# A change to a kernel

A Trainium2 kernel in Tile. Each change is traced through the code before it is run; then its result is given, and at the end why.

## The inputs

From the reference program:

~~~python
D_MODEL = 1024
BATCH = 1
SEQ = 512
DEPTH = 1
CTX_LEN = 256
GRID_W = 64
FOURIER_W = 512
FOURIER_GROUPS = 8
RWKV_W = D_MODEL - FOURIER_W
HEAD = 64
N_HEADS = RWKV_W // HEAD
N_DIR = 2
DECAY_RANK = 64
ICLR_RANK = 64
GATE_RANK = 128
D_FF = 2816
RWKV_PROJ_W = 3 * RWKV_W + N_DIR * DECAY_RANK + N_DIR * ICLR_RANK + GATE_RANK
PROJ_W = FOURIER_W + RWKV_PROJ_W
NORM_EPS = 1e-6
GN_EPS = 64e-5
KK_EPS = 1e-12
N_HEADS_2 = 8
HEAD_DIM = 64
D_ATT = N_HEADS_2 * HEAD_DIM
WIN_ROWS_MAX = 8
WIN_COLS = 16
D_CONV = 512
CONV_WIDTH = 31
N_GROUPS = 4
EXPERTS_PER_GROUP = 8
N_EXPERTS = N_GROUPS * EXPERTS_PER_GROUP
TOP_K_IN_GROUP = 2
D_EXPERT = 512
MOE_BLOCK = 128
NEG_INF = -1e30
Q0 = 0
K0 = Q0 + D_ATT
V0 = K0 + D_ATT
GLU0 = V0 + D_ATT
GA0 = GLU0 + 2 * D_CONV
GB0 = GA0 + D_MODEL
D_IN = GB0 + D_MODEL
_drawn_inputs = setup_inputs
def setup_inputs(seed=0):
    out = dict(first_inputs(seed))
    for name, value in second_inputs(seed + 1).items():
        if name != "x":
            out[name + "_2"] = value
    return out
def setup_inputs(seed=0):
    import zlib
    import numpy as np
    out = dict(_drawn_inputs(seed))
    spreads = {}
    factors = {'ctx': 3.136,
     'c_ctx': 5.579,
     'norm1_g': 2.714,
     'norm2_g': 3.098,
     'decay_w2': 8.0,
     'iclr_a2': 5.759,
     'k_k': 8.0,
     'k_a': 5.389,
     'gn_g': 8.0,
     'gn_b': 8.0,
     'fourier_g': 4.579,
     'ffn_conv_b': 6.745,
     'ctx_2': 3.907,
     'b_mod_2': 6.845,
     'norm_mix_2': 8.0,
     'rpb_2': 8.0,
     'conv_b_2': 8.0,
     'conv_ln_g_2': 8.0,
     'conv_ln_b_2': 8.0,
     'norm_ffn_2': 4.977,
     'b_router_group_2': 8.0,
     'b_router_expert_2': 8.0,
     'final_norm_2': 2.832}
    for name, (base, spread) in spreads.items():
        noise = np.random.default_rng([zlib.crc32(name.encode()), seed]).standard_normal(out[name].shape)
        drawn = base * np.exp(spread * noise) if base else spread * noise
        out[name] = jnp.asarray(drawn.astype(out[name].dtype))
    for name, factor in factors.items():
        out[name] = (out[name] * factor).astype(out[name].dtype)
    return out
~~~

## The kernel

This version passes the check below. Parts that the changes do not touch are left out, as marked.

~~~python
import math
from contextlib import ExitStack
import numpy as np
import concourse.bass as bass
import concourse.tile as tile
from concourse import mybir
from concourse._compat import with_exitstack
F32 = mybir.dt.float32
F32R = mybir.dt.float32r
BF16 = mybir.dt.bfloat16
I32 = mybir.dt.int32
AF = mybir.ActivationFunctionType
OP = mybir.AluOpType
AX = mybir.AxisListType
PSUM = bass.MemoryType.PSUM
ENG = mybir.EngineType
D = 1024
T = 512
TC = 256
# ... lines 20 to 45 left out
        st = (i < t) if d == 0 else (i > t)
# ... lines 47 to 51 left out
    same = lambda s: (i[:, None] // s) == (i[None, :] // s)
# ... lines 53 to 63 left out
def _dft():
    k = np.arange(64)
    ang = 2 * np.pi * ((k[:, None] * k[None, :]) % 64) / 64
    C, S = np.cos(ang), np.sin(ang)
    cs = np.zeros((128, 4, 128))
    for g in range(2):
        gs = slice(64 * g, 64 * g + 64)
# ... lines 71 to 81 left out
    for var, J in enumerate((0, 1, 3)):
# ... lines 83 to 88 left out
    row = lambda a: np.tile(np.asarray(a, np.float32)[None, :], (128, 1))
# ... lines 90 to 114 left out
    taps = lambda w: np.concatenate([_cols(r) for r in np.asarray(w).reshape(-1, np.asarray(w).shape[-1])], axis=1)
# ... lines 116 to 123 left out
_VEC_N = dict(c=8, c_ctx=8, c_2=8, c_ctx_2=8, ada_b=48, b_mod_2=48, norm1_g=8, norm2_g=8, final_g=8, norm_mix_2=8,
              norm_ffn_2=8, final_norm_2=8, decay_w0=8, iclr_a0=8, k_k=4, k_a=4, r_k=4, gn_g=4, gn_b=4, fourier_g=4,
              ffn_conv_b=44, conv_b_2=4, conv_ln_g_2=4, conv_ln_b_2=4, rwkv_conv_w=36, ffn_conv_w=396, conv_w_2=124)
# ... lines 127 to 136 left out
def tile_kernel(ctx, tc, I, out, dump=None, stop=99):
    nc = tc.nc
    pe, dve, act, pool, sp = nc.tensor, nc.vector, nc.scalar, nc.gpsimd, nc.sync
    dump = dump or (lambda n, a: None)
    cst = ctx.enter_context(tc.tile_pool(name="cst", bufs=1))
    ps = ctx.enter_context(tc.tile_pool(name="ps", bufs=1, space=PSUM))
    opened = {}
    def opn(name, side=None):
        p = tc.tile_pool(name=name, bufs=1, side=side, reuse_waits="tile")
        opened[name] = p
        return p.__enter__()
    def cls(*names):
        for n in names or list(opened)[::-1]:
            opened.pop(n).__exit__(None, None, None)
    def bank(tag, bufs, shape=(128, 512)):
        return ps.tile(list(shape), F32, tag=tag, bufs=bufs, name=tag)
    RIGHT = "right"
# ... lines 154 to 160 left out
    def V(n, i=None):
        o, w = _VEC_OFF[n]
        return VT[:, o:o + w] if i is None else VT[:, o + i:o + i + 1]
    ident = C("ident")
    ones32 = cst.tile([128, 32], F32, name="ones32")
    pool.memset(ones32, 1.0)
    sum32 = cst.tile([128, 32], F32, name="sum32")
    pool.memset(sum32, 1.0 / 32)
    bias_c = cst.tile([128, 4], F32, name="bias_c")
# ... lines 170 to 174 left out
    xT = ctx.enter_context(tc.tile_pool(name="xp", bufs=1, reuse_waits="tile")).tile([128, 8, T], F32, name="xT")
    xk = lambda k: xT[:, k, :]
    XIN = [2]
    def load_fm(pool_, src, ntok, dst):
        for tb in range(ntok // 128):
            xin = pool_.tile([128, D], F32, tag="xin", bufs=XIN[0], name="xin")
            sp.dma_start(xin, src[tb * 128:(tb + 1) * 128, :])
            for hf in range(2):
                p = bank("mm", 3)
                for k in range(4):
                    pe.transpose(p[:, k * 128:(k + 1) * 128], xin[:, (hf * 4 + k) * 128:(hf * 4 + k + 1) * 128], ident)
                dve.tensor_copy(dst[:, hf * 4:hf * 4 + 4, tb * 128:(tb + 1) * 128],
# ... lines 187 to 201 stand in the diff
        for j in range(nb):
            pe.matmul(pc[:, j:j + 1], s4[:, 128 * j:128 * j + 128], sum32[:, :1], start=True, stop=True)
        sr = pool_.tile([128, 2, 4], F32, tag="rs", bufs=2, name="rs")
        act.activation(sr[:, 0, :nb], pc[:, :nb], AF.Sqrt, scale=1.0 / dim, bias=bias_c[:, eps_col:eps_col + 1])
        dve.reciprocal(sr[:, 1, :nb], sr[:, 0, :nb])
        pb = bank(*tag)
        for j in range(nb):
            pe.matmul(pb[:, 128 * j:128 * j + 128], sr[:, 1, j:j + 1].to_broadcast([128, 128]), ident, start=True,
                      stop=True)
        return pb
    def head_sums(o, sq, nb):
        for b in range(nb):
            pe.matmul(o[:, b], sq[:, 128 * b:128 * b + 128], C("hind")[:, 0::16], start=True, stop=True)
    def head_bcast(o, rc, nb):
        for b in range(nb):
            for h in range(2):
                pe.matmul(o[64 * h:64 * h + 64, 128 * b:128 * b + 128], rc[:, b, h:h + 1].to_broadcast([128, 64]), ident,
                          start=True, stop=True, skip_group_check=True)
    def rsqrt_of(pool_, pk, nb, scale, eps_col):
        rc = pool_.tile([128, 2, nb, 2], F32, tag=f"rc{nb}", bufs=2, name="rc")
        act.activation(rc[:, 0], pk, AF.Sqrt, scale=scale, bias=bias_c[:, eps_col:eps_col + 1])
        dve.reciprocal(rc[:, 1], rc[:, 0])
        return rc[:, 1]
    def modulate(xk, scale, shift, hH, hL, eng):
        for k in range(8):
            act.activation(hH(k), xk(k), AF.Identity, scale=scale(k), bias=shift(k))
            dve.tensor_scalar(xk(k), xk(k), scale(k), shift(k), op0=OP.mult, op1=OP.add)
            eng(k).tensor_tensor(hL(k), xk(k), hH(k).bitcast(F32), op=OP.subtract)
    def normed(pool_, xk, yk, ntok, tag=("nrm", 1)):
# ... lines 231 to 244 stand in the diff
            self.have = {}
            self.parts, self.pbufs = pool_, 2
        def fetch(self, b):
            w = min(self.blk, self.src.shape[1] - b * self.blk)
            raw = self.pool.tile([128, self.kt, self.blk], F32, tag="wraw", bufs=self.bufs, name="wraw")
            self.last = self.eng.dma_start(raw[:, :, :w], self.src[:, b * self.blk:b * self.blk + w].rearrange(
                "(k p) n -> p k n", p=128))
            return raw
        def get(self, m):
            if m in self.have:
                return self.have[m]
            per = self.blk // 128
            if m // per not in self.have.setdefault("raw", {}):
                self.have["raw"] = {m // per: self.fetch(m // per)}
            raw = self.have["raw"][m // per][:, :, (m % per) * 128:(m % per) * 128 + 128]
            H = self.parts.tile([128, self.kt, 128], F32R, tag="wH", bufs=self.pbufs, name="wH")
            L = self.parts.tile([128, self.kt, 128], F32R, tag="wL", bufs=self.pbufs, name="wL")
            act.activation(H, raw, AF.Copy)
            pool.tensor_tensor(L, raw, H.bitcast(F32), op=OP.subtract)
            return H, L
    def dense(o, wHL, k0, k1, hH, hL, start=True, stop=True, off=0):
        H, L = wHL
        n = k1 - k0
        for i, k in enumerate(range(k0, k1)):
            st, en = start and i == 0, stop and i == n - 1
            pe.matmul(o, H[:, k, :], hH(k), start=st, stop=False)
            pe.matmul(o, H[:, k, :], hL(k), start=False, stop=False)
            pe.matmul(o, L[:, k, :], hH(k), start=False, stop=en)
# ... lines 273 to 278 left out
    def mods_parts(pool_, b, r, ncol, eng=sp):
        W, bias = ((I["ada_w"], "ada_b"), (I["w_mod_2"], "b_mod_2"))[b]
        nj, nq, o = ncol // 4, ncol // 512, ncol // 128 * r
        pm = bank("nrm", 1)
        for k in range(8):
            w = pool_.tile([128, ncol], F32, tag="wmod", bufs=4 if ncol > 1024 else 2, name="wmod")
            eng.dma_start(w, W[128 * k:128 * k + 128, ncol * r:ncol * r + ncol])
            for j in range(4):
                pe.matmul(pm[32 * j:32 * j + 32, :nj], silu_c[:, b, k, :], w[:, nj * j:nj * j + nj],
                          start=k == 0, stop=k == 7, skip_group_check=True)
            yield
        sm = pool_.tile([128, nj], F32, tag="smod", bufs=1, name="smod")
        act.activation(sm[:, :nj], pm[:, :nj], AF.Copy)
        yield
        pt = bank("nrm", 1)
        for q in range(nq):
            pe.transpose(pt[:, 128 * q:128 * q + 128], sm[:, 128 * q:128 * q + 128], ident)
        for v in range(2):
            dve.tensor_tensor(MOD[:, b, v, o:o + 4 * nq].rearrange("p (j q) -> p q j", q=nq),
                              pt[:, :128 * nq].rearrange("p (q j m) -> p q j m", q=nq, j=4)[:, :, :, v],
                              V(bias)[:, o:o + 4 * nq].rearrange("p (j q) -> p q j", q=nq), op=OP.add)
        yield
    def mods(*a):
        for _ in mods_parts(*a):
# ... lines 303 to 311 left out
    def mvec(b, v, which, k):
        i = ("sh1", "sc1", "g1", "sh2", "sc2", "g2").index(which) * 8 + k
        return MOD[:, b, v, i:i + 1]
    SCL = cst.tile([128, 2, 2, 2, 8], F32, name="SCL")
    def scales(b, v, which, g):
        i = 8 if which == 0 else 32
        dve.scalar_tensor_tensor(SCL[:, b, v, which], MOD[:, b, v, i:i + 8], 1.0, V(g), op0=OP.add, op1=OP.mult)
# ... lines 319 to 323 left out
    W2 = fx.tile([128, 512], F32, name="W2")
    A2 = fx.tile([128, 512], F32, name="A2")
    half = fx.tile([128, 2, 8], F32, name="half")
# ... lines 327 to 336 left out
    hH = inr.tile([128, 8, T], F32R, name="hH")
    hL = inr.tile([128, 8, T], F32R, name="hL")
    ph1 = opn("ph1")
    cH = ph1.tile([128, 8, TC], F32R, name="cH")
    cL = ph1.tile([128, 8, TC], F32R, name="cL")
    ip = opn("ph0")
    cT = ip.tile([128, 8, TC], F32, name="cT")
    xn = ip.tile([128, 8, T], F32, name="xn")
    kh, kl = (lambda k: hH[:, k, :]), (lambda k: hL[:, k, :])
    ck, cl = (lambda k: cH[:, k, :]), (lambda k: cL[:, k, :])
    XIN[0] = 6
    load_fm(ip, I["ctx"], TC, cT)
    load_fm(ip, I["x"], T, xT)
    XIN[0] = 2
# ... lines 351 to 353 left out
    ws = Stream(inr, I["w_in"], 8, 128)
    ws.pbufs = 1
    ws.have[8] = ws.get(8)
# ... lines 357 to 364 left out
    def split(dstH, dstL, src):
        act.activation(dstH, src, AF.Copy)
        dve.tensor_tensor(dstL, src, dstH.bitcast(F32), op=OP.subtract)
    def conv3(y, x, n, i):
        cw = lambda tap: V("rwkv_conv_w", tap * 12 + i)
        act.activation(y, x, AF.Copy, scale=cw(1))
# ... lines 371 to 374 left out
    NT = T + TC
    cls("ph0")
    ph2 = opn("ph2")
    ws.parts, ws.pbufs = ph2, 2
# ... lines 379 to 386 left out
        pc = bank("ch", 2)[:, :TC]
# ... lines 388 to 411 left out
    sums = [joint(m) for m in (8, 9)]
# ... lines 413 to 418 left out
    for i in range(4):
        for b0, nb in ((0, 2), (2, 4)):
            pb = bank("inv", 2)[:, :128 * nb]
# ... lines 422 to 436 left out
    ws.parts, ws.pbufs = inr, 1
    def late():
        jobs = iter(range(2, 6))
        for i, m in enumerate((0, 1, 2, 3, 4, 5, 6, 7, 18)):
# ... lines 441 to 450 left out
            raw = inr.tile([128, T], F32, tag="st", bufs=2, name="st")
# ... lines 452 to 455 left out
            st = inr.tile([128, T], F32, tag="st", bufs=2, name="st")
# ... lines 457 to 465 left out
    SEG = {}
# ... lines 467 to 480 left out
            sp.dma_start(bass.AP(tensor=t[:].tensor, offset=t[:].offset, ap=[[PITCH, 16], [512, 8], [1, 512]]), z)
            sp.dma_start(t[:, 4096:], z[:16, :64])
            l.append(t)
    def diag(t):
        a = t[:]
# ... lines 486 to 492 stand in the diff
        t0 = TC + 128 * ls if lat else 128 * (s if d == 0 else 1 - s)
        tk = slice(t0, t0 + 128)
        def seg(pool_, nm, src, o):
            t = pool_.tile([128, 4, 128], F32, tag=nm, bufs=PB, name=nm)
            sp.dma_start(t, src[:, :, o:o + 128])
            return t
        Ks, KKs = seg(rx, "Ks", k_sp, t0), seg(rx, "KKs", kk_sp, t0)
        Rs = seg(rq2, "Rs", r_sp, t0 - TC) if lat else None
        sg = rx.tile([128, 4, 2, 65], F32, tag="sg", bufs=PB, name="sg")
        av = rx.tile([128, 4, 128], F32, tag="av", bufs=PB, name="av")
        for src, w, col in ((TW, W2, 0), (AD, A2, 1)):
# ... lines 504 to 507 left out
            for p in range(4):
                x = pp[:, 128 * p:128 * p + 128]
                o = av[:, p, :] if col else sg[:, p, :, 1:]
                act.activation(o, x if col else x.rearrange("p (c t) -> p c t", c=2), AF.Tanh, scale=0.5,
                               bias=half[:, col, 4 * d + p:4 * d + p + 1])
# ... lines 513 to 522 left out
        act.activation(Ef, sg, AF.Exp, scale=-sgn)
        act.activation(Eb, sg, AF.Exp, scale=sgn, bias=bias_c[:, 3:4])
        yield
        PC = rq.tile([128, 4, 2, 1], F32, tag=f"PC{d}", bufs=3, name="PC")
# ... lines 527 to 530 left out
        ch = lambda a: a.rearrange("p a (c t) -> p a c t", c=2)
# ... lines 532 to 593 left out
    def base(d):
# ... lines 595 to 597 left out
        W = rx.tile([64, 16, 16], F32, tag="Wt", bufs=2, name="Wt")
# ... lines 599 to 662 left out
    def chain(d, j):
# ... lines 664 to 700 left out
        if s >= 2:
            lc = (t0 - TC) // 64 + c
            py = ps2[:, 1]
            for p in range(4):
                for hs in heads:
                    pe.matmul(py[hs, p, :], GV[hs, p, hs], AR[hs, p, c, 1, :], start=True, stop=False,
                              skip_group_check=True)
                for h, hs in enumerate(heads):
                    pe.matmul(py[hs, p, :], UV[:, p, hs], Ar[:, p, h, :], start=False, stop=True,
                              skip_group_check=True)
# ... lines 711 to 724 left out
    def fourier_tables():
        cs = fp.tile([128, 512], F32, name="cs")
# ... lines 727 to 764 left out
    def w_out(pool_, src0, HL, g):
        ws = Stream(pool_, I["w_out"][src0:src0 + 512, :], 4, 128, 1 if g is None else 2)
        ws.pbufs = ws.bufs
        H, L = HL
        pick = (lambda a: a) if g is None else (lambda a: part(a, g))
        for m in range(8):
            p = bank(*(("nrm", 1) if g is None else ("mm", 3)))
            p = p if g is None else p[:, :256]
            dense(p, ws.get(m), 0, 4, lambda k: pick(H[:, k, :]), lambda k: pick(L[:, k, :]))
            x = pick(xT[:, m, :])
            dve.scalar_tensor_tensor(x, like(p, x), mvec(0, 0, "g1", m), x, op0=OP.mult, op1=OP.add)
            yield
    def fourier_out():
# ... lines 778 to 784 stand in the diff
            split(FH[:, m, :], FL[:, m, :], fy[:, m, :])
        dump("YHf", fy)
        yield
        yield from w_out(fo, 0, (FH, FL), None)
    def fillers():
        for m in range(4):
            yield from fourier(m)
# ... lines 792 to 802 stand in the diff
            return a.rearrange("p (a t) -> p a t", a=4)[:, sl]
        return a.rearrange("p q (a t) -> p q a t", a=4)[:, :, sl]
    def readout(g):
        def load(src, nm):
            t = sub.tile([128, 4, 2, 128], F32, tag=nm, bufs=1, name=nm)
            sp.dma_start(t, part(src, g))
# ... lines 809 to 864 left out
    def output(g):
        yield from readout(g)
        yield from w_out(wo, 512, (RH, RL), g)
    for s in range(-1, 6):
# ... lines 869 to 873 left out
        if s == 1:
            for _ in pace[0]:
                pass
            cls("inr")
            rq2 = opn("chp2", "right")
            YE = rq2.tile([128, 4, 2, 128], F32, name="YE")
            fy = opn("fyp", "right").tile([128, 4, T], F32, name="fy")
            fp = opn("fou", "right")
            cs, tab = fourier_tables()
            pace[:] = [fillers(), 0.0, PACE]
        if s == 5:
            for _ in pace[0]:
                pass
            cls("fhl", "fyp", "chx")
# ... lines 888 to 894 stand in the diff
        even, odd = [], []
        if s >= 0:
            for d in range(2):
                even += [chain(d, 2 * s), levels(d, 2 * s + 1)]
                odd.append(chain(d, 2 * s + 1))
        if s < 5:
            for d in range(2):
                even.append(ahead(d, s + 1))
                odd.append(invert(d, s + 1))
        together(*even)
# ... lines 905 to 996 stand in the diff
    sp.dma_start(WR, I["w_router"])
    CB = mc.tile([128, 36], F32, name="CB")
    sp.dma_start(CB, I["b_router"])
    PS = mc.tile([128, 2, 8], F32, name="PS")
    RB16 = mc.tile([128, 2, 128], BF16, name="RB16")
    pool.dma_start(RB16.rearrange("p a n -> p (a n)"), I["rank"])
    def rc(n):
# ... lines 1004 to 1014 stand in the diff
            pt = bank("inv", 2)
            pe.transpose(pt[:8, :128], a, ident)
            st = mc.tile([8, 128], F32, tag="st8", bufs=1, name="st8")
            act.activation(st, pt[:8, :128], AF.Copy)
            sp.dma_start(md[v], st)
            sp.dma_start(PS[:, v], md[v].rearrange("j q -> (j q)").rearrange("(p k) -> p k", k=8))
        pc = bank("inv", 2)
        for k in range(8):
            pe.matmul(pc[:, :36], sh[:, k:k + 1].to_broadcast([128, 128]), WR[:, k, :], start=k == 0, stop=k == 7)
# ... lines 1024 to 1091 stand in the diff
        NM = tp.tile([128, 3, 32], F32, name="NM")
        sp.dma_start(NM, I["att_mask"])
        def conv(m):
            pa = bank("mm", 3)
            dense(pa, ws.get(12 + m), 0, 8, kh, kl)
            pg = bank("mm", 3)
            dense(pg, ws.get(16 + m), 0, 8, kh, kl)
            sg = tp.tile([128, T], F32, tag="sgl", bufs=1, name="sgl")
            act.activation(sg, pg, AF.Sigmoid)
            u = tp.tile([128, T + 30], F32, tag="u", bufs=2, name="u")
# ... lines 1102 to 1113 left out
        def attend(i, J, B8):
            var = (0, 1, 1, 2)[J]
            po = bank("ch", 2)[:, :128]
            w0 = (0, 8, 24, 32)[J]
            PT = []
            for h in range(2):
# ... lines 1120 to 1125 left out
                L = tp.tile([128, 256], F32, tag="Ls", bufs=2, name="Ls")
                dve.tensor_tensor(L, p[:, :256], B8[h][:, var].rearrange("p r c -> p (r c)"), op=OP.add)
                st = tp.tile([128, 8], F32, tag="st", bufs=4, name="st")
# ... lines 1129 to 1136 left out
                dve.tensor_scalar(P, P, st[:, 6:7], None, op0=OP.mult)
                pt = bank("inv", 2)
                for n in range(4):
                    pe.transpose(pt[:, 128 * n:128 * n + 128], P[:, 128 * n:128 * n + 128], ident)
                x = tp.tile([128, 4, 128], F32, tag="PT", bufs=2, name="PT")
                act.activation(x, pt.rearrange("p (n c) -> p n c", n=4), AF.Copy)
                PT.append(x)
            for n in range(4):
                for h in range(2):
                    hs = slice(64 * h, 64 * h + 64)
                    v = Vw[:, i, 2 * J + n, hs] if n < 2 else Vx[:, i, n - 2, hs]
# ... lines 1148 to 1153 stand in the diff
            for h in range(2):
                b = tp.tile([128, 3, 8, 32], F32, tag="B8", bufs=2, name="B8")
                for var, off in enumerate((16, 8, 0)):
                    pool.tensor_tensor(b[:, var], RB[:, 2 * i + h, :, off:off + 32],
                                       NM[:, var:var + 1, :].to_broadcast([128, 8, 32]), op=OP.add)
# ... lines 1159 to 1169 stand in the diff
        ATL = mp.tile([128, 4, T], F32R, name="ATL")
        CH = mp.tile([128, 4, T], F32R, name="CH")
        CL = mp.tile([128, 4, T], F32R, name="CL")
        for i in range(4):
            split(ATH[:, i, :], ATL[:, i, :], ATT[:, i, :])
        mean_w = mp.tile([128, 128], F32, name="mean_w")
        pool.memset(mean_w, 1.0 / 512)
        pm = bank("nrm", 1)
        for i in range(4):
            pe.matmul(pm, mean_w, CY[:, i, :], start=i == 0, stop=i == 3)
        for i in range(4):
            dve.tensor_tensor(CY[:, i, :], CY[:, i, :], pm, op=OP.subtract)
        pb = rstd_bcast(mp, lambda k: CY[:, k, :], 4, T, 512, 0)
# ... lines 1183 to 1187 left out
        with tc.tile_pool(name="mrw", bufs=1, reuse_waits="tile") as mw:
            wsb = Stream(mw, W2[:, 28 * 128:], 8, 128, bufs=2)
            wsa = Stream(mw, I["w_att_out_2"], 4, 128, bufs=2)
            wsc = Stream(mw, I["w_conv_out_2"], 4, 128, bufs=2)
            for m in range(8):
                p = bank("mm", 3)
                dense(p, wsb.get(m), 0, 8, kh, kl)
                gb = mw.tile([128, T], F32, tag="gb", bufs=2, name="gb")
                act.activation(gb, p, AF.Sigmoid)
                pa = bank("inv", 2)
                dense(pa, wsa.get(m), 0, 4, lambda k: ATH[:, k, :], lambda k: ATL[:, k, :])
                pc = bank("ch", 2)
                dense(pc, wsc.get(m), 0, 4, lambda k: CH[:, k, :], lambda k: CL[:, k, :])
# ... lines 1201 to 1209 stand in the diff
    GT = mo.tile([128, 2, 4], F32, name="GT")
    GTE = [mo.tile([128, 4, 32], F32R, name=f"GTE{i}") for i in range(2)]
    OV = mo.tile([128, 16], I32, name="OV")
    LG = mo.tile([128, 4, 36], F32, name="LG")
    mwp = opn("moew")
    WLOAD = {}
    def fetch(P):
        W = WLOAD[P] = {}
        def get(n, e, k, h):
            W[n, e % 2, h] = weight(I[n][e].rearrange("(p k) n -> p (k n)", k=k)[:, 2048 * h:2048 * h + 2048])
# ... lines 1220 to 1232 left out
    with tc.tile_pool(name="wow", bufs=1, side=RIGHT, reuse_waits="tile") as mw:
# ... lines 1234 to 1237 left out
        ws = Stream(mw, I["w_o_2"], 8, 128)
# ... lines 1239 to 1241 left out
        def after(m):
            x = xT[:, m, :]
            sq = mw.tile([128, T], F32, tag="sq", bufs=2, name="sq")
# ... lines 1245 to 1248 left out
            pt = bank("inv", 2)
# ... lines 1250 to 1252 left out
        for m in range(8):
# ... lines 1254 to 1257 left out
            with tc.issue_after(ws.last.ins):
                for _ in range(2 if m < 4 else 1):
                    next(fetching, None)
            dve.scalar_tensor_tensor(xT[:, m, :], p, mvec(1, 0, "g1", m), xT[:, m, :], op0=OP.mult, op1=OP.add)
# ... lines 1262 to 1264 left out
        s4 = mw.tile([128, T], F32, tag="sq", bufs=2, name="sq")
        act.activation(s4, psq, AF.Copy)
        pc = bank("inv", 2)
        for j in range(4):
            pe.matmul(pc[:, j:j + 1], s4[:, 128 * j:128 * j + 128], sum32[:, :1], start=True, stop=True)
        act.activation(RS[:, 0], pc[:, :4], AF.Sqrt, scale=1.0 / D, bias=bias_c[:, 0:1])
# ... lines 1271 to 1276 stand in the diff
        for j in range(4):
# ... lines 1278 to 1284 stand in the diff
        return
    ex = opn("ex", "right")
    rstd = RS[:, 1]
    SB = ex.tile([128, 2, T], F32, name="SB")
    SLO = ex.tile([128, 2, 4], F32, name="SLO")
    HT = [ex.tile([128, 4, 8, 128], F32R, name=f"HT{i}") for i in range(2)]
    rt = opn("rt", "right")
    def small(shape, nm, dt=F32):
        return rt.tile([128] + list(shape), dt, name=nm)
    def bl(a, n):
        return a[:, :, None].to_broadcast([128, a.shape[1], n])
# ... lines 1296 to 1304 left out
    ge, gs = small([4, 4], "ge"), small([4], "gs")
# ... lines 1306 to 1311 left out
        act.activation(t, x, AF.Identity, scale=rstd[:, tb:tb + 1])
# ... lines 1313 to 1321 left out
    exd, dn = small([4], "ex"), small([4], "dn")
# ... lines 1323 to 1367 left out
        dve.reduce_sum(gs, ge, axis=AX.X)
        dve.scalar_tensor_tensor(dn, exd, 1.0, gs, op0=OP.add, op1=OP.mult)
# ... lines 1370 to 1402 left out
        pg = bank("inv", 2)
# ... lines 1404 to 1421 left out
        py = [bank("ch", 2) for _ in range(2)]
# ... lines 1423 to 1428 left out
        H = e2p.tile([128, D], F32R, tag="YH", bufs=1, name="YH")
        L = e2p.tile([128, D], F32R, tag="YL", bufs=1, name="YL")
        for hf in range(2):
# ... lines 1432 to 1462 left out
    for P in range(NE // 2):
# ... lines 1464 to 1466 left out
        W = WLOAD.pop(P)
# ... lines 1468 to 1492 left out
    with tc.For_i(0, nblk, 1) as b:
        eb = nc.values_load(OV[0:1, bass.ds(b, 1)], engines=[ENG.SP], min_val=0, max_val=NE - 1)
        W = {}
# ... lines 1496 to 1499 left out
        pg = bank("nrm", 1)
# ... lines 1501 to 1511 left out
        for _ in dispatch(XT[0], S, 64):
# ... lines 1513 to 1525 left out
        sq = fn.tile([128, D], F32, tag="fsq", bufs=2, name="fsq")
        act.activation(sq, xr, AF.Square, accum_out=fs[:, 0:1])
# ... lines 1528 to 1568 left out
    I = {k: nc.dram_tensor("in_" + k, v.shape, mybir.dt.from_np(v.dtype), kind="ExternalInput").ap()
         for k, v in A.items()}
# ... lines 1571 to 1575 left out
~~~

## The check

Each version is built for the chip and then run in the instruction-level simulator with its race detector on. The run must end, and the outputs must be finite and agree with the reference within bounds. A version can fail by a data race, a semaphore race, a deadlock, NaN or inf, wrong values, a read of memory that it has not written, or a refusal by the build. The simulator fills memory that was never written with NaN and refuses most reads of bytes that still belong to an earlier tile. Tile gives a tile its slot at its first write; tiles of one tag take their slots in the order in which the code first writes them, while other ready work may be reordered; a deadlock over slots is found when the kernel is built.

## Change 1, to the kernel above

~~~diff
--- before.py
+++ after.py
@@ -187,15 +187,15 @@
                                 p.rearrange("p (k t) -> p k t", k=4))
     def like(a, b):
         return a if len(b.shape) == 2 else a.rearrange("p (a t) -> p a t", a=b.shape[1])
-    def rstd_bcast(pool_, xk, nk, ntok, dim, eps_col, tag=("nrm", 1), sqb=2):
+    def rstd_bcast(pool_, xk, nk, ntok, dim, eps_col, tag=("nrm", 1), sq_=("sq", 2)):
         p4 = bank(*tag)
         for k in range(nk):
-            sq = pool_.tile([128, T], F32, tag="sq", bufs=sqb, name="sq")
+            sq = pool_.tile([128, ntok if sq_[0] == "sq2" else T], F32, tag=sq_[0], bufs=sq_[1], name="sq")
             act.activation(like(sq[:, :ntok], xk(k)), xk(k), AF.Square)
             j = k % 4
             pe.matmul(p4[32 * j:32 * j + 32, :ntok], ones32, sq[:, :ntok], start=k < 4, stop=k >= nk - 4,
                       skip_group_check=True)
-        s4 = pool_.tile([128, T], F32, tag="sq", bufs=sqb, name="sq")
+        s4 = pool_.tile([128, ntok if sq_[0] == "sq2" else T], F32, tag=sq_[0], bufs=sq_[1], name="sq")
         act.activation(s4[:, :ntok], p4[:, :ntok], AF.Copy)
         nb = ntok // 128
         pc = bank(*tag)
@@ -231,14 +231,15 @@
         pb = rstd_bcast(pool_, xk, 8, ntok, D, 0, tag)
         for k in range(8):
             dve.tensor_tensor(yk(k), xk(k), like(pb[:, :ntok], xk(k)), op=OP.mult)
-    def modulated(pool_, xk, ntok, scale, shift, hH, hL, tag=("nrm", 1)):
-        pb = rstd_bcast(pool_, xk, 8, ntok, D, 0, tag)
+    def two_parts(h, x, scale, pb, shift, hH, hL):
+        dve.scalar_tensor_tensor(h, x, scale, pb, op0=OP.mult, op1=OP.mult)
+        act.activation(hH, h, AF.Identity, bias=shift)
+        dve.scalar_tensor_tensor(hL, h, shift, hH.bitcast(F32), op0=OP.add, op1=OP.subtract)
+    def modulated(pool_, xk, ntok, scale, shift, hH, hL, tag=("nrm", 1), hm="hm", sq=("sq", 2)):
+        pb = rstd_bcast(pool_, xk, 8, ntok, D, 0, tag, sq)
         for k in range(8):
-            h = like(pool_.tile([128, T], F32, tag="hm", bufs=3, name="hm")[:, :ntok], xk(k))
-            dve.tensor_tensor(h, xk(k), like(pb[:, :ntok], xk(k)), op=OP.mult)
-            act.activation(hH(k), h, AF.Identity, scale=scale(k), bias=shift(k))
-            dve.tensor_scalar(h, h, scale(k), shift(k), op0=OP.mult, op1=OP.add)
-            dve.tensor_tensor(hL(k), h, hH(k).bitcast(F32), op=OP.subtract)
+            h = like(pool_.tile([128, ntok if hm == "hm2" else T], F32, tag=hm, bufs=3, name="hm")[:, :ntok], xk(k))
+            two_parts(h, xk(k), scale(k), like(pb[:, :ntok], xk(k)), shift(k), hH(k), hL(k))
     class Stream:
         def __init__(self, pool_, src, kt, blk, bufs=2, eng=sp):
             self.pool, self.src, self.kt, self.blk, self.bufs, self.eng = pool_, src, kt, blk, bufs, eng
@@ -486,7 +487,7 @@
         return bass.AP(tensor=a.tensor, offset=a.offset, ap=[[PITCH // 4, 64], [64, 16], [1, 16]])
     def chunk(t, c, h):
         return t[8 * c:8 * c + 8, :4096].rearrange("(q h) (i t) -> h i q t", h=2, t=64)[h]
-    PB, LATE, PACE, PACE5, LD, UB, GB = 1, 0.4, 0.25, 1.0, 7, 3, 5
+    PB, LATE, PACE, PACE5, LD, UB, GB, NB1 = 1, 0.4, 0.25, 1.0, 7, 3, 4, 2
     def prep(d, s):
         lat = s >= 2
         ls = s - 2 if d == 0 else 5 - s
@@ -778,7 +779,7 @@
         fo = opn("fhl", "right")
         FH = fo.tile([128, 4, T], F32R, name="FH")
         FL = fo.tile([128, 4, T], F32R, name="FL")
-        pb = rstd_bcast(fo, lambda k: fy[:, k, :], 4, T, 512, 0, sqb=1)
+        pb = rstd_bcast(fo, lambda k: fy[:, k, :], 4, T, 512, 0, sq_=("sq", 1))
         yield
         for m in range(4):
             dve.scalar_tensor_tensor(fy[:, m, :], fy[:, m, :], V("fourier_g", m), pb, op0=OP.mult, op1=OP.mult)
@@ -792,11 +793,13 @@
         cls("fou")
         out = fourier_out()
         next(out), next(out)
-        for j in range(6):
+        for j in range(NB1):
             yield from mods_parts(fl, 1, j, 1024)
-            for _ in range(1 + (j % 3 == 1)):
+            for _ in range(2):
                 next(out, None)
                 yield
+        for _ in out:
+            yield
     def part(a, g):
         sl = slice(1, 3) if g == 0 else slice(0, 4, 3)
         if len(a.shape) == 2:
@@ -888,7 +891,7 @@
             rh = opn("rhl", "right")
             RH = rh.tile([128, 4, T], F32R, name="RH")
             RL = rh.tile([128, 4, T], F32R, name="RL")
-            sub, wo = opn("rdo", "right"), opn("wo", "right")
+            wo, sub = opn("wo", "right"), opn("rdo", "right")
             G2 = sub.tile([128, 512], F32, name="G2")
             sp.dma_start(G2, I["gate_g2"])
             pace[:] = [output(0), 0.0, PACE5]
@@ -905,92 +908,12 @@
         together(*odd)
     for _ in pace[0]:
         pass
-    for _ in output(1):
-        pass
-    dump("YHr", RH)
-    dump("x1", xT)
+    cls("chl", "chp", "chc")
     scales(0, 0, 1, "norm2_g")
     for v in range(2):
         scales(1, v, 0, "norm_mix_2")
-    scales(1, 0, 1, "norm_ffn_2")
-    if stop <= 4:
-        cls()
-        return
-    cls()
-    yp = opn("yp")
-    YH = yp.tile([128, 8, T], F32R, name="YH")
-    YL = yp.tile([128, 8, T], F32R, name="YL")
-    with tc.tile_pool(name="ffr", bufs=1, side=RIGHT, reuse_waits="tile") as fr, tc.tile_pool(name="ffn", bufs=1, reuse_waits="tile") as fp:
-        AH = fr.tile([128, 22, T], F32R, name="AH")
-        AL = fr.tile([128, 22, T], F32R, name="AL")
-        hH, hL = YH, YL
-        for g in range(2):
-            modulated(fp, lambda k: part(xT[:, k, :], g), 256, lambda k: SCL[:, 0, 0, 1, k:k + 1],
-                      lambda k: mvec(0, 0, "sh2", k), lambda k: part(hH[:, k, :], g), lambda k: part(hL[:, k, :], g))
-        grid = lambda a: a.rearrange("p (r w) -> p r w", w=64)
-        taps = [(dy, dx) for dy in (-1, 0, 1) for dx in (-1, 0, 1) if (dy, dx) != (0, 0)]
-        def up(m):
-            raw = fp.tile([128, 8, 128], F32, tag="wu", bufs=3, name="wu")
-            sp.dma_start(raw, I["ffn_w_up"][:, 128 * m:128 * m + 128].rearrange("(k p) n -> p k n", p=128))
-            H = fp.tile([128, 8, 128], F32R, tag="uH", bufs=2, name="uH")
-            L = fp.tile([128, 8, 128], F32R, tag="uL", bufs=2, name="uL")
-            act.activation(H, raw, AF.Copy)
-            pool.tensor_tensor(L, raw, H.bitcast(F32), op=OP.subtract)
-            p = bank("mm", 3)
-            for g in range(2):
-                dense(part(p, g), (H, L), 0, 8, lambda k: part(hH[:, k, :], g), lambda k: part(hL[:, k, :], g))
-            y = fp.tile([128, T], F32, tag="cv", bufs=3, name="cv")
-            act.activation(y, p, AF.Identity, scale=V("ffn_conv_w", 4 * 44 + m), bias=V("ffn_conv_b", m))
-            pg, yg = grid(p), grid(y)
-            for dy, dx in taps:
-                r0, r1, c0, c1 = max(0, -dy), 8 - max(0, dy), max(0, -dx), 64 - max(0, dx)
-                o = yg[:, r0:r1, c0:c1]
-                dve.scalar_tensor_tensor(o, pg[:, r0 + dy:r1 + dy, c0 + dx:c1 + dx],
-                                         V("ffn_conv_w", (3 * (dy + 1) + dx + 1) * 44 + m), o, op0=OP.mult, op1=OP.add)
-            return y
-        def down(acc, half, i):
-            raw = fp.tile([128, 512], F32, tag="wd", bufs=3, name="wd")
-            sp.dma_start(raw, I["ffn_w_down"][128 * i:128 * i + 128, 512 * half:512 * half + 512])
-            H = fp.tile([128, 512], F32R, tag="dH", bufs=2, name="dH")
-            L = fp.tile([128, 512], F32R, tag="dL", bufs=2, name="dL")
-            act.activation(H, raw, AF.Copy)
-            pool.tensor_tensor(L, raw, H.bitcast(F32), op=OP.subtract)
-            for j in range(4):
-                cs = slice(128 * j, 128 * j + 128)
-                st, en = i == 0, i == 21
-                pe.matmul(acc[j], H[:, cs], AH[:, i, :], start=st, stop=False)
-                pe.matmul(acc[j], H[:, cs], AL[:, i, :], start=False, stop=False)
-                pe.matmul(acc[j], L[:, cs], AH[:, i, :], start=False, stop=en)
-        def finish(acc, half):
-            for j in range(4):
-                m = 4 * half + j
-                dve.scalar_tensor_tensor(xT[:, m, :], acc[j], mvec(0, 0, "g2", m), xT[:, m, :], op0=OP.mult, op1=OP.add)
-        accs = lambda: [bank(t, n) for t, n in (("inv", 2), ("inv", 2), ("ch", 2), ("ch", 2))]
-        acc = accs()
-        for i in range(22):
-            g, v = up(i), up(22 + i)
-            act.activation(g, g, AF.Silu)
-            dve.tensor_tensor(g, g, v, op=OP.mult)
-            split(AH[:, i, :], AL[:, i, :], g)
-            if i:
-                down(acc, 0, i - 1)
-        down(acc, 0, 21)
-        finish(acc, 0)
-        acc = accs()
-        for i in range(22):
-            down(acc, 1, i)
-        finish(acc, 1)
-        dump("x2", xT)
-        pb = rstd_bcast(fp, xk, 8, T, D, 0)
-        for k in range(8):
-            dve.scalar_tensor_tensor(xT[:, k, :], xT[:, k, :], V("final_g", k), pb, op0=OP.mult, op1=OP.mult)
-    cls("yp")
-    dump("x3", xT)
-    if stop <= 5:
-        return
     NE, NOV, NW = 32, 15, 10
     mc = opn("moec")
-    GROW = mc.tile([128, D], F32, name="GROW")
     RC = mc.tile([128, _RC.shape[1]], F32, name="RC")
     sp.dma_start(RC, I["rconst"])
     WR = mc.tile([128, 8, 36], F32, name="WR")
@@ -1004,11 +927,6 @@
         o, w = _RC_OFF[n]
         return RC[:, o:o + w]
     def router_constants():
-        for hf in range(2):
-            pt = bank("inv", 2)
-            for k in range(4):
-                pe.transpose(pt[:, 128 * k:128 * k + 128], mvec(1, 0, "g2", 4 * hf + k).to_broadcast([128, 128]), ident)
-            act.activation(GROW[:, 512 * hf:512 * hf + 512], pt, AF.Copy)
         md = dram.tile([2, 8, 128], F32, name="md")
         sh = MOD[:, 1, 0, 24:32]
         for v, a in enumerate((SCL[:, 1, 0, 1, :], sh)):
@@ -1024,68 +942,211 @@
         dve.tensor_tensor(CB, CB, pc[:, :36], op=OP.add)
         for k in range(8):
             dve.tensor_scalar(WR[:, k, :], WR[:, k, :], SCL[:, 1, 0, 1, k:k + 1], None, op0=OP.mult)
-    hp_ = tc.tile_pool(name="h2p", bufs=1, reuse_waits="tile")
-    hpool = hp_.__enter__()
-    hH = hpool.tile([128, 8, T], F32R, name="h3H")
-    hL = hpool.tile([128, 8, T], F32R, name="h3L")
+    yp = opn("yp")
+    hH = yp.tile([128, 8, T], F32R, name="hH2")
+    hL = yp.tile([128, 8, T], F32R, name="hL2")
     kh, kl = (lambda k: hH[:, k, :]), (lambda k: hL[:, k, :])
+    def feed_input(g, tag):
+        modulated(fp, lambda k: part(xT[:, k, :], g), 256, lambda k: SCL[:, 0, 0, 1, k:k + 1],
+                  lambda k: mvec(0, 0, "sh2", k), lambda k: part(hH[:, k, :], g), lambda k: part(hL[:, k, :], g),
+                  tag, "cv", ("cv", 3))
+    def up_weights(m):
+        raw = fp.tile([128, 8, 128], F32, tag="wu", bufs=2, name="wu")
+        sp.dma_start(raw, I["ffn_w_up"][:, 128 * m:128 * m + 128].rearrange("(k p) n -> p k n", p=128))
+        H = fp.tile([128, 8, 128], F32R, tag="uH", bufs=4, name="uH")
+        L = fp.tile([128, 8, 128], F32R, tag="uL", bufs=4, name="uL")
+        act.activation(H, raw, AF.Copy)
+        pool.tensor_tensor(L, raw, H.bitcast(F32), op=OP.subtract)
+        return H, L
+    def up(p, w, g):
+        dense(part(p, g), w, 0, 8, lambda k: part(hH[:, k, :], g), lambda k: part(hL[:, k, :], g))
+    for _ in readout(1):
+        pass
+    cls("rdo")
+    fp = opn("ffn")
+    feed_input(0, ("ch", 2))
+    for _ in w_out(wo, 512, (RH, RL), 1):
+        pass
+    dump("YHr", RH)
+    dump("x1", xT)
+    if stop <= 4:
+        cls()
+        return
+    began = {}
+    for m, t in ((0, "inv"), (22, "inv"), (1, "ch"), (23, "ch")):
+        began[m] = bank(t, 2), up_weights(m)
+        up(*began[m], 0)
+    feed_input(1, ("nrm", 1))
+    cls("wo", "rhl", "chp2", "fil", "fix")
+    fr = opn("ffr", "right")
+    AH = fr.tile([128, 22, T], F32R, name="AH")
+    AL = fr.tile([128, 22, T], F32R, name="AL")
+    grid = lambda a: a.rearrange("p (r w) -> p r w", w=64)
+    taps = [(dy, dx) for dy in (-1, 0, 1) for dx in (-1, 0, 1) if (dy, dx) != (0, 0)]
+    def lifted(m):
+        if m in began:
+            p, w = began[m]
+            up(p, w, 1)
+        else:
+            p, w = bank("mm", 3), up_weights(m)
+            dense(p, w, 0, 8, kh, kl)
+        y = fp.tile([128, T], F32, tag="cv", bufs=3, name="cv")
+        act.activation(y, p, AF.Identity, scale=V("ffn_conv_w", 4 * 44 + m), bias=V("ffn_conv_b", m))
+        pg, yg = grid(p), grid(y)
+        for dy, dx in taps:
+            r0, r1, c0, c1 = max(0, -dy), 8 - max(0, dy), max(0, -dx), 64 - max(0, dx)
+            o = yg[:, r0:r1, c0:c1]
+            dve.scalar_tensor_tensor(o, pg[:, r0 + dy:r1 + dy, c0 + dx:c1 + dx],
+                                     V("ffn_conv_w", (3 * (dy + 1) + dx + 1) * 44 + m), o, op0=OP.mult, op1=OP.add)
+        return y
+    def down(pool_, acc, c0, i):
+        w = 128 * len(acc)
+        raw = pool_.tile([128, w], F32, tag="wd", bufs=2 * 512 // w, name="wd")
+        sp.dma_start(raw, I["ffn_w_down"][128 * i:128 * i + 128, c0:c0 + w])
+        H = pool_.tile([128, w], F32R, tag="dH", bufs=2 if w == 512 else 3, name="dH")
+        L = pool_.tile([128, w], F32R, tag="dL", bufs=2 if w == 512 else 3, name="dL")
+        act.activation(H, raw, AF.Copy)
+        pool.tensor_tensor(L, raw, H.bitcast(F32), op=OP.subtract)
+        for j, o in enumerate(acc):
+            cs = slice(128 * j, 128 * j + 128)
+            pe.matmul(o, H[:, cs], AH[:, i, :], start=i == 0, stop=False)
+            pe.matmul(o, H[:, cs], AL[:, i, :], start=False, stop=False)
+            pe.matmul(o, L[:, cs], AH[:, i, :], start=False, stop=i == 21)
+    def finish(m, p):
+        dve.scalar_tensor_tensor(xT[:, m, :], p, mvec(0, 0, "g2", m), xT[:, m, :], op0=OP.mult, op1=OP.add)
+    acc = None
+    for i in range(24):
+        if i < 22:
+            g, v = lifted(i), lifted(22 + i)
+            act.activation(g, g, AF.Silu)
+            dve.tensor_tensor(g, g, v, op=OP.mult)
+            split(AH[:, i, :], AL[:, i, :], g)
+        if i >= 2:
+            acc = acc or [bank(t, 2) for t in ("inv", "inv", "ch", "ch")]
+            down(fp, acc, 0, i - 2)
+    for m in range(4):
+        finish(m, acc[m])
+    cls("ffn")
     W2 = I["w_in_2"]
-    atp = tc.tile_pool(name="attp", bufs=1, reuse_waits="tile")
-    ap = atp.__enter__()
+    inw = opn("inw")
+    ws = Stream(inw, W2, 8, 128)
+    cx = opn("cx")
+    cH = cx.tile([128, 8, TC], F32R, name="c2H")
+    cL = cx.tile([128, 8, TC], F32R, name="c2L")
+    ck, cl = (lambda k: cH[:, k, :]), (lambda k: cL[:, k, :])
+    gs = cx.tile([128, 8], F32, name="gs")
+    dve.tensor_tensor(gs, V("final_g"), SCL[:, 1, 0, 0, :], op=OP.mult)
+    ip = opn("ctmp")
+    cT = ip.tile([128, 8, TC], F32, name="c2T")
+    XIN[0] = 1
+    load_fm(ip, I["ctx_2"], TC, cT)
+    modulated(ip, lambda k: cT[:, k, :], TC, lambda k: SCL[:, 1, 1, 0, k:k + 1], lambda k: mvec(1, 1, "sh1", k), ck, cl,
+              hm="hm2", sq=("sq2", 2))
+    cls("ctmp")
+    ns, dn = opn("nsum"), opn("dn")
+    pq = bank("nrm", 1)
+    PQ = [ns.tile([128, T], F32, name=f"PQ{v}") for v in range(2)]
+    def strip(j, a, start, stop):
+        pe.matmul(pq[32 * j:32 * j + 32], ones32, a, start=start, stop=stop, skip_group_check=True)
+    def squares(m):
+        for v in range(2):
+            sq = PQ[v] if m == 0 else ns.tile([128, T], F32, tag="sq", bufs=2, name="sq")
+            act.activation(sq, xk(m), AF.Square, scale=V("final_g", m) if v else 1.0)
+            if 0 < m < 6:
+                dve.tensor_tensor(PQ[v], PQ[v], sq, op=OP.add)
+            elif m >= 6:
+                strip(2 * v + m - 6, sq, m == 7, True)
+    for m in range(4):
+        squares(m)
+    for m0, t in ((4, "inv"), (6, "ch")):
+        acc = [bank(t, 2) for _ in range(2)]
+        for i in range(22):
+            down(dn, acc, 128 * m0, i)
+        if m0 == 6:
+            for v in range(2):
+                strip(2 * v, PQ[v], True, False)
+        for j in range(2):
+            finish(m0 + j, acc[j])
+            squares(m0 + j)
+    dump("x2", xT)
+    s4 = ns.tile([128, T], F32, tag="sq", bufs=2, name="sq")
+    act.activation(s4, pq, AF.Copy)
+    pc = bank("nrm", 1)
+    for v in range(2):
+        for j in range(4):
+            pe.matmul(pc[:, 4 * v + j:4 * v + j + 1], s4[64 * v:64 * v + 64, 128 * j:128 * j + 128],
+                      sum32[64 * v:64 * v + 64, :1], start=True, stop=True)
+    rr = cx.tile([128, 6, 4], F32, name="rr")
+    eps = bias_c[:, 0:1]
+    act.activation(rr[:, 0], pc[:, :4], AF.Sqrt, scale=1.0 / D, bias=eps)
+    dve.reciprocal(rr[:, 1], rr[:, 0])
+    dve.tensor_tensor(rr[:, 2], rr[:, 1], rr[:, 1], op=OP.mult)
+    dve.tensor_tensor(rr[:, 2], rr[:, 2], pc[:, 4:8], op=OP.mult)
+    act.activation(rr[:, 3], rr[:, 2], AF.Sqrt, scale=1.0 / D, bias=eps)
+    dve.reciprocal(rr[:, 4], rr[:, 3])
+    dve.tensor_tensor(rr[:, 5], rr[:, 1], rr[:, 4], op=OP.mult)
+    cls("dn", "nsum", "ffr")
+    def on_all(r):
+        pb = bank("nrm", 1)
+        for j in range(4):
+            pe.matmul(pb[:, 128 * j:128 * j + 128], r[:, j:j + 1].to_broadcast([128, 128]), ident, start=True, stop=True)
+        return pb
+    ip = opn("in2")
+    pb = on_all(rr[:, 5])
+    for k in range(8):
+        h = ip.tile([128, T], F32, tag="hm", bufs=3, name="hm")
+        two_parts(h, xk(k), gs[:, k:k + 1], pb, mvec(1, 0, "sh1", k), kh(k), kl(k))
+    pb = on_all(rr[:, 1])
+    for k in range(8):
+        dve.scalar_tensor_tensor(xT[:, k, :], xT[:, k, :], V("final_g", k), pb, op0=OP.mult, op1=OP.mult)
+    dump("x3", xT)
+    if stop <= 5:
+        cls()
+        return
+    GA = opn("g2r", "right").tile([128, 8, T], F32, name="GA")
+    g3 = opn("g3r", "right")
+    ATT = g3.tile([128, 4, T], F32, name="ATT")
+    CY = g3.tile([128, 4, T], F32, name="CY")
+    ap = opn("attp", "right")
     qP = ap.tile([128, 4, 4, 8, 16], F32, name="qP")
     kT = ap.tile([128, 4, T], F32, name="kT")
     kC = ap.tile([128, 4, TC], F32, name="kC")
     Vw = ap.tile([128, 4, 8, 128], F32, name="Vw")
     Vx = ap.tile([128, 4, 2, 128], F32, name="Vx")
-    with tc.tile_pool(name="in2", bufs=1, reuse_waits="tile") as ip:
-        cH = ip.tile([128, 8, TC], F32R, name="c2H")
-        cL = ip.tile([128, 8, TC], F32R, name="c2L")
-        cT = ip.tile([128, 8, TC], F32, name="c2T")
-        load_fm(ip, I["ctx_2"], TC, cT)
-        modulated(ip, lambda k: cT[:, k, :], TC, lambda k: SCL[:, 1, 1, 0, k:k + 1], lambda k: mvec(1, 1, "sh1", k),
-                  lambda k: cH[:, k, :], lambda k: cL[:, k, :])
-        modulated(ip, xk, T, lambda k: SCL[:, 1, 0, 0, k:k + 1], lambda k: mvec(1, 0, "sh1", k), kh, kl)
-        ws = Stream(ip, W2, 8, 256)
-        ck, cl = (lambda k: cH[:, k, :]), (lambda k: cL[:, k, :])
-        for m in range(12):
-            w = ws.get(m)
-            i = m % 4
-            p = bank("mm", 3)
-            dense(p, w, 0, 8, kh, kl)
-            if m >= 4:
-                pc = bank("ch", 2)[:, :TC]
-                dense(pc, w, 0, 8, ck, cl)
-            if m < 4:
-                for J in range(4):
-                    act.activation(qP[:, i, J], p.rearrange("p (r c) -> p r c", r=8)[:, :, 16 * J:16 * J + 16], AF.Copy)
-            elif m < 8:
-                act.activation(kT[:, i, :], p, AF.Copy)
-                dve.tensor_copy(kC[:, i, :], pc)
-            else:
-                vc = ip.tile([128, 4, 8, 32], F32, tag="vc", bufs=2, name="vc")
-                for J, w0 in enumerate((0, 8, 24, 32)):
-                    act.activation(vc[:, J], p.rearrange("p (r c) -> p r c", r=8)[:, :, w0:w0 + 32], AF.Copy)
-                vx = ip.tile([128, TC], F32, tag="vx", bufs=2, name="vx")
-                dve.tensor_copy(vx, pc)
-                vcf = vc.rearrange("p j r c -> p (j r c)")
-                for g in range(2):
-                    pt = bank("inv", 2)
-                    for n in range(4):
-                        pe.transpose(pt[:, 128 * n:128 * n + 128], vcf[:, 128 * (4 * g + n):128 * (4 * g + n) + 128], ident)
-                    dve.tensor_copy(Vw[:, i, 4 * g:4 * g + 4, :], pt.rearrange("p (n c) -> p n c", n=4))
+    for m in range(4, 12):
+        i = m % 4
+        pc = bank("inv", 2)[:, :TC]
+        dense(pc, ws.get(m), 0, 8, ck, cl)
+        if m < 8:
+            act.activation(kC[:, i, :], pc, AF.Copy)
+            continue
+        vx = ip.tile([128, TC], F32, tag="vx", bufs=2, name="vx")
+        act.activation(vx, pc, AF.Copy)
+        pt = bank("ch", 2)
+        for n in range(2):
+            pe.transpose(pt[:, 128 * n:128 * n + 128], vx[:, 128 * n:128 * n + 128], ident)
+        act.activation(Vx[:, i], pt[:, :256].rearrange("p (n c) -> p n c", n=2), AF.Copy)
+    for m in range(12):
+        i = m % 4
+        p = bank("mm", 3)
+        dense(p, ws.get(m), 0, 8, kh, kl)
+        if m < 4:
+            for J in range(4):
+                act.activation(qP[:, i, J], p.rearrange("p (r c) -> p r c", r=8)[:, :, 16 * J:16 * J + 16], AF.Copy)
+        elif m < 8:
+            act.activation(kT[:, i, :], p, AF.Copy)
+        else:
+            vc = ip.tile([128, 4, 8, 32], F32, tag="vc", bufs=2, name="vc")
+            for J, w0 in enumerate((0, 8, 24, 32)):
+                act.activation(vc[:, J], p.rearrange("p (r c) -> p r c", r=8)[:, :, w0:w0 + 32], AF.Copy)
+            vcf = vc.rearrange("p j r c -> p (j r c)")
+            for g in range(2):
                 pt = bank("inv", 2)
-                for n in range(2):
-                    pe.transpose(pt[:, 128 * n:128 * n + 128], vx[:, 128 * n:128 * n + 128], ident)
-                dve.tensor_copy(Vx[:, i], pt[:, :256].rearrange("p (n c) -> p n c", n=2))
-    g2p = tc.tile_pool(name="g2r", bufs=1, side=RIGHT, reuse_waits="tile")
-    gr = g2p.__enter__()
-    GA = gr.tile([128, 8, T], F32, name="GA")
-    g3p = tc.tile_pool(name="g3r", bufs=1, side=RIGHT, reuse_waits="tile")
-    gr = g3p.__enter__()
-    ATT = gr.tile([128, 4, T], F32, name="ATT")
-    CY = gr.tile([128, 4, T], F32, name="CY")
+                for n in range(4):
+                    pe.transpose(pt[:, 128 * n:128 * n + 128], vcf[:, 128 * (4 * g + n):128 * (4 * g + n) + 128], ident)
+                dve.tensor_copy(Vw[:, i, 4 * g:4 * g + 4, :], pt.rearrange("p (n c) -> p n c", n=4))
+    cls("in2", "cx")
     with tc.tile_pool(name="att2", bufs=1, reuse_waits="tile") as tp:
-        ws = Stream(tp, W2, 8, 256)
         RB = tp.tile([128, 8, 8, 48], F32, name="RB")
         sp.dma_start(RB, I["rpb_rows"])
         dve.tensor_scalar(RB, RB, 8.0, None, op0=OP.mult)
@@ -1148,6 +1209,7 @@
                     pe.matmul(po[hs, :], v, PT[h][:, n, :], start=n == 0, stop=n == 3, skip_group_check=True)
             dve.tensor_copy(ATT[:, i, :].rearrange("p (r c) -> p r c", r=8)[:, :, 16 * J:16 * J + 16],
                             po.rearrange("p (r c) -> p r c", r=8))
+        modulation = (x for j in range(2 * NB1, 12) for x in mods_parts(tp, 1, j, 512))
         for i in range(4):
             conv(i)
             B8 = []
@@ -1159,11 +1221,16 @@
                 B8.append(b)
             for J in range(4):
                 attend(i, J, B8)
+                for _ in range(4):
+                    next(modulation, None)
                 if J % 2:
                     gate_a(2 * i + J // 2)
-            if i == 2:
+            if i == 3:
+                for _ in modulation:
+                    pass
+                scales(1, 0, 1, "norm_ffn_2")
                 router_constants()
-    atp.__exit__(None, None, None)
+    cls("attp", "inw")
     dump("att", ATT)
     with tc.tile_pool(name="mrg", bufs=1, reuse_waits="tile") as mp:
         ATH = mp.tile([128, 4, T], F32R, name="ATH")
@@ -1201,9 +1268,9 @@
                 dve.tensor_tensor(GA[:, m, :], GA[:, m, :], pa, op=OP.mult)
                 dve.tensor_tensor(gb, gb, pc, op=OP.mult)
                 dve.tensor_tensor(GA[:, m, :], gb, GA[:, m, :], op=OP.add)
-    hp_.__exit__(None, None, None)
-    g3p.__exit__(None, None, None)
+    cls("yp", "g3r")
     mo = opn("moe")
+    GROW = mo.tile([128, D], F32, name="GROW")
     XM = mo.tile([128, 4, D], F32, name="XM")
     RS = mo.tile([128, 2, 4], F32, name="RS")
     SLF = mo.tile([128, 2, 4], F32, name="SLF")
@@ -1271,6 +1338,11 @@
         dve.reciprocal(RS[:, 1], RS[:, 0])
         for _ in fetching:
             pass
+        for hf in range(2):
+            pt = bank("mm", 3)
+            for k in range(4):
+                pe.transpose(pt[:, 128 * k:128 * k + 128], mvec(1, 0, "g2", 4 * hf + k).to_broadcast([128, 128]), ident)
+            act.activation(GROW[:, 512 * hf:512 * hf + 512], pt, AF.Copy)
         LT = mw.tile([128, T], F32, tag="sq", bufs=2, name="sq")[:36]
         dve.tensor_copy(LT, plg[:36])
         pl = bank("inv", 2)[:, :144].rearrange("p (b n) -> p b n", b=4)
@@ -1278,7 +1350,7 @@
             pe.transpose(pl[:, j, :], LT[:, 128 * j:128 * j + 128], ident[:36, :36])
         dve.tensor_tensor(LG, pl, RS[:, 1, :, None].to_broadcast([128, 4, 36]), op=OP.mult)
         dve.tensor_tensor(LG, LG, CB[:, None, :].to_broadcast([128, 4, 36]), op=OP.add)
-    g2p.__exit__(None, None, None)
+    cls("g2r")
     dump("xmid", xT)
     if stop <= 6:
         cls()
~~~

### Trace

1. Hunks in order.
- `rstd_bcast`: `sqb` becomes `sq_=(tag, bufs)`.
- `two_parts` is new; `modulated` takes tags `hm`, `sq`.
- `GB` 5→4, new `NB1 = 2`.
- `fourier_out`: `sq_=("sq", 1)`, the same as before.
- `fillers`: `mods_parts(fl, 1, j, 1024)` for j in 0..1 only, then drains `out`.
- `wo` and `rdo` open in swapped order.
- `cls("chl","chp","chc")` replaces `cls()`; `scales(1, 0, 1, ...)` and the FFN move.
- `GROW` moves from `mc` to `mo`.
- New FFN with `began` banks; joint norm in `pq`, `PQ`, `rr`; the context projection is split out.
- `modulation` generator inside attention; `router_constants` at `i == 3`.
- Pool closes; `GROW` is filled later from bank "mm".

2. Are all columns of `MOD[:, 1]` written before being read? With ncol=1024, `o = 8*r` and `4*nq = 8`, so j=0,1 write columns 0..15 (sh1, sc1). `scales(1, v, 0, ...)` reads 8..15, and the early `mvec(1, ., "sh1")` reads 0..7. With ncol=512, nq=1, `o = 4*r`, and j=4..11 write 16..47. `scales(1, 0, 1)` reads 32..39 and `router_constants` reads 24..31, both after `for _ in modulation: pass`. The g1 (16..23) and g2 (40..47) reads come after attention. Each part yields 10 times, so 8 parts give 80 yields: 64 pulled, 16 drained. The body of `gate_a` is left out.

3. Does "nrm" (bufs 1) cycle in `modulation`? `pm` is read by the copy into `sm` before `pt` is written, and `pt` is read by the adds before the next `pm`. `attend` and `conv` use "ch", "inv" and "mm" in the printed lines. Each tile is released before its successor is written.

4. `feed_input` with tag "cv" (3 slots, `[128, T]`). All uses pass bufs 3 and one shape. `sq` is released after its matmul, `s4` after the `pc` matmuls, `h` after `hL`. With `("ch", 2)`: `p4` takes slot A, `pc` slot B, and `pb` needs A, freed by the copy into `s4`. `scalar_tensor_tensor(h, x, scale, pb)` has one PSUM tensor input, which is legal. The arithmetic is x·scale·rstd + shift, and `hL = (h+shift) - hH`, matching the removed lines.

5. `began` banks. m=0,22 hold both "inv" slots, m=1,23 both "ch" slots, until `lifted` at i=0,1. `w_out(..., 1)` uses "mm" and `feed_input(1)` uses "nrm", so neither needs a held slot. `acc` is first written at i=2, after `lifted(1)` and `lifted(23)` have read their banks. `uH`/`uL` have 4 slots for four held weights; `up_weights(2)` waits on m=0, released by `up(p, w, 1)`. No cycle forms.

6. Two groups in one bank. `up(..., 0)` writes columns 128..383 with start and ends with stop. `up(p, w, 1)` starts later on columns 0..127 and 384..511. The Trainium skill, "PSUM — Partial Sum Buffer", states that a starting matmul clears bits over the bank, not data. Group 0 is finished, so its sums stay. The x columns of g=0 come from `output(0)`, drained by `for _ in pace[0]` earlier.

7. `lifted` with "cv": g and v hold two slots, the next g takes the third, and the next v waits for the release of the earlier v, whose last read is the product into g. It closes.

8. The `pq` strips, by hand. `strip(2*v + m - 6, sq, m == 7, True)`:
- m=0 writes the squares into `PQ[v]` directly; m=1..5 add into it. m=4,5 run after `finish` in the "inv" round.
- At m0=6, `strip(0, PQ[0], True, False)` and `strip(2, PQ[1], True, False)` start quadrants 0 and 2.
- m=6: strips 0 and 2, start False, stop True: accumulate.
- m=7: strips 1 and 3, start True, stop True.
Each start clears only its own quadrant, so strip 1 leaves strip 0 intact. All 128 partitions × 512 columns are written before `s4` reads them. `finish(0..3)` precedes `squares(0..3)`.

9. The sums. `s4[64v:64v+64]` times `sum32` = 1/32 over 64 partitions gives strip 2v plus strip 2v+1. Column set 0..3 is Σx², and 4..7 is Σ(g·x)². r1 = 1/sqrt(Σx²/D+eps); the second norm needs mean((x·g·r1)²) = r1²·Σ(gx)²/D, which `rr[:, 2]` forms. `rr[:, 5]` = r1·r2 and `gs` = final_g·SCL, so h = x·g·SCL·r1·r2. It reads `xk(k)` before the in-place scaling by `on_all(rr[:, 1])`, which Tile orders as write after read. The values match.

10. The neighbours of those matmuls on TensorE. For v=0 the operands start at partition 0 with K=64; for v=1 both start at partition 64. The Trainium skill, "TensorE: Matmul & The Clock Gate", states that the row of the tile position follows the start partition of `lhsT`/`rhs`, and that matmuls in distinct row groups run concurrently. So v=0 is row tile 0 and v=1 is row tile 64. Both write `pc = bank("nrm", 1)`, one tile and one bank, partitions 0..127, columns 0..3 and 4..7.

11. Does anything order them? The eight matmuls follow one another directly. All depend on the single copy into `s4`, so no wait falls between j=3 of v=0 and j=0 of v=1. The columns are disjoint, so no data dependency exists, and Tile gives two TensorE instructions queue order only. The PSUM page of step 6 states that different row tiles must not access one bank at once, and that with one or two columns per matmul the sums go wrong silently. Here each writes one column into the same four quadrants. This is an unordered bank conflict. The printed passing matmuls (`head_bcast`, `mods_parts`, `rstd_bcast`) differ only in column tile, with K=128 from partition 0; the `py[hs, ...]` matmuls of `chain` with `GV[hs]` write different quadrants per row tile.

12. Remaining places. `ws.get(m)` for m=4..11 and then 0..11: blk 128 gives `per = 1`, each call refetches, and H, L are not cached. `ws` in `inw` stays open through attention. The context is modulated with tags "hm2"/"sq2" of width 256. `kC` and `Vx` are written in the first loop. `GROW` is written before the expert code.

13. Pools. Left stack: moec, yp, ffn (closed), inw, cx, ctmp (closed), nsum, dn (both closed), in2; closes run in reverse. The opening of `fil`, `fix`, `chl` is left out, as is the use of `GB`. FFN peak: xT 16, yp 32, AH/AL 88, ffn about 8+32+6+12 = 58 KiB, 194 KiB plus `cst` and `mc`, whose sizes are left out; the total cannot be formed.

14. Weighing. Indices, slots and arithmetic close. Space is tight but not shown to exceed the limit. The one fault in the printed lines is steps 10–11: the v=0 and v=1 matmuls from different row tiles write `pc` back to back on every schedule. The forecast is a PSUM bank conflict reported as a data race, unless the build refuses first for space or the detector accepts queue order.

Verdict before the run: it fails with a data race (chance of passing: 35 in 100).

### Result

The version failed with a data race.

~~~text
PsumBankConflict: PSUM bank conflict (core 0): PE WRITE(nrm_10485) and the earlier PE WRITE(nrm_10485) both use PSUM bank 7, partitions 0-31, and nothing orders them: the earlier instruction is PE instruction #5516 and engine PE is only synchronized with PE instructions through #5504. PSUM collision: two Tensor Engine matmuls from different row tiles (stationary operands at SBUF partitions 0 and 64, tiling mode 64x128) write the same PSUM bank quadrant (partitions 0-127 and 0-127) without ordering. The PE array runs different row tiles of one tiling mode concurrently; on trn2 this is NRT error 1004 (PSUM_COLLISION) at 4 or more fp32 columns per matmul and silently wrong sums at 1-2 columns.
Prior Instruction I-10489 :  PE Matmult out=[dt.float32@nrm_10485_set+3:[[512, 128], [1, 1]]] in=[dt.float32@sum32_67_set:[[32, 64], [1, 1]], dt.float32@sq_10483_set+384:[[512, 64], [1, 128]]] start_tensor_calc=True stop_tensor_calc=True tile_size=(64, 128) tile_position=(0, 0) 
Current Instruction I-10490 :  PE Matmult out=[dt.float32@nrm_10485_set+4:[[512, 128], [1, 1]]] in=[dt.float32@sum32_67_set+2048:[[32, 64], [1, 1]], dt.float32@sq_10483_set+32768:[[512, 64], [1, 128]]] start_tensor_calc=True stop_tensor_calc=True tile_size=(64, 128) tile_position=(64, 0) 
~~~

## Trying a fix

Steps 10 and 11 found this. Instructions I-10489 and I-10490 are `v=0, j=3` and `v=1, j=0`, columns 3 and 4 of `nrm_10485`, row tiles 0 and 64. The fix gives each of these two row tiles its own bank: `mm` is idle here and needs no extra wait.

~~~diff
--- before.py
+++ after.py
@@ -1072,15 +1072,15 @@
     s4 = ns.tile([128, T], F32, tag="sq", bufs=2, name="sq")
     act.activation(s4, pq, AF.Copy)
-    pc = bank("nrm", 1)
+    pc = [bank("nrm", 1), bank("mm", 3)]
     for v in range(2):
         for j in range(4):
-            pe.matmul(pc[:, 4 * v + j:4 * v + j + 1], s4[64 * v:64 * v + 64, 128 * j:128 * j + 128],
+            pe.matmul(pc[v][:, j:j + 1], s4[64 * v:64 * v + 64, 128 * j:128 * j + 128],
                       sum32[64 * v:64 * v + 64, :1], start=True, stop=True)
     rr = cx.tile([128, 6, 4], F32, name="rr")
     eps = bias_c[:, 0:1]
-    act.activation(rr[:, 0], pc[:, :4], AF.Sqrt, scale=1.0 / D, bias=eps)
+    act.activation(rr[:, 0], pc[0][:, :4], AF.Sqrt, scale=1.0 / D, bias=eps)
     dve.reciprocal(rr[:, 1], rr[:, 0])
     dve.tensor_tensor(rr[:, 2], rr[:, 1], rr[:, 1], op=OP.mult)
-    dve.tensor_tensor(rr[:, 2], rr[:, 2], pc[:, 4:8], op=OP.mult)
+    dve.tensor_tensor(rr[:, 2], rr[:, 2], pc[1][:, :4], op=OP.mult)
     act.activation(rr[:, 3], rr[:, 2], AF.Sqrt, scale=1.0 / D, bias=eps)
     dve.reciprocal(rr[:, 4], rr[:, 3])
~~~

The two row tiles now write different banks, and each bank receives four matmuls of one row tile, so the reported pair cannot conflict. The values stay the same, since both readers follow their tile. No SBUF is added. The one added PSUM tile takes an `mm` slot whose earlier readers in `lifted` do not wait on it, so no slot cycle appears. What remains is a later fault in attention, the modulation parts or the experts that the stop hid. Chance of passing: 85 in 100.

The patched version passed the check.

The run confirms that the row-tile conflict is gone and that no further fault stops the check; the patched version was not run on a chip. The patch cures the fault: the eight matmuls stay, but each row tile writes its own bank, so they may still overlap. It gives up one `mm` slot until the product into `rr[:, 2]` has read it. The `mm` tiles that come last before it are those of `load_fm` for `ctx_2`, not those of `lifted`; their readers, the copies into `cT`, do not wait on it either. No other printed place needs the same repair.

## Why change 1 failed

The rule that decides the case comes from the Trainium skill, "PSUM — Partial Sum Buffer": different row tiles of one tiling mode must not write one bank and 32-partition quadrant at once, and disjoint columns do not help. Before the change, the matmuls with `sum32[:, :1]` contracted over all 128 partitions, a single row tile.

A chip would be harmed: by that page, one-column matmuls that collide give silently wrong sums (not run).

The trace in hindsight. Steps 10 and 11 decided it: they placed v=0 and v=1 in different row tiles that write one bank, and step 11 named the pair that the message reports. Step 9 is wrong in one detail that the verdict does not rest on: `rr[:, 2]` holds r1²·Σ(gx)², and the division by D comes from `scale=1.0 / D` in the next Sqrt. Step 2 left `gate_a` unseen, and step 13 rested on left-out pool openings and sizes. The result settles both doubts of step 14: the build found space, and the detector does not accept queue order between these two row tiles, which write the same bank and quadrants. The trace named no second fault, and none showed: the patched version differs only in the bank and columns of the v=1 sums, keeps the `began` banks, the strips and `modulation`, and passes.

To carry over. When a change slices both matmul operands by partition, so that the slices lie in different row tiles (here at 0 and 64), check whether matmuls from those row tiles write the same PSUM bank and quadrant with nothing beyond queue order between them; disjoint columns do not make them safe.
